# A change to a kernel

A Trainium2 kernel in raw Bass. Each change is traced through the code before it is run; then its result is given, and at the end why.

## The inputs

From the reference program:

~~~python
D_MODEL = 2048
BATCH = 1
SEQ = 256
DEPTH = 2
HEAD_DIM = 128
DN_HEADS = 6
DN_CONV = 4
DN_CHUNK = 64
POOL_WINDOWS = (2, 4, 8, 16)
POOL_GROUPS = 4
POOL_GROUP_DIM = 128
SWA_HEADS = 6
SWA_KV_HEADS = 2
SWA_WINDOW = 128
SWA_BLOCK = 128
ROPE_THETA = 10000.0
D_FF = 5632
FFN_CONV = 3
NORM_EPS = 1e-6
DN_W = DN_HEADS * HEAD_DIM
POOL_W = POOL_GROUPS * POOL_GROUP_DIM
SWA_W = SWA_HEADS * HEAD_DIM
SWA_KV_W = SWA_KV_HEADS * HEAD_DIM
MIX_W = DN_W + POOL_W + SWA_W
IN_SIZES = (3 * DN_W, DN_W, DN_HEADS, DN_HEADS, POOL_W, SWA_W, SWA_KV_W, SWA_KV_W)
IN_W = int(sum(IN_SIZES))
IN_OFFSETS = tuple(int(v) for v in np.cumsum(IN_SIZES)[:-1])
kernel_name = "hybrid_parallel_heads_deltanet_pool_swa"
_drawn_inputs = setup_inputs
def setup_inputs(seed: int = 0) -> dict:
    key = jax.random.key(seed)
    ks = jax.random.split(key, 24)
    f32 = jnp.float32
    def nrm(k, shape, scale):
        return jax.random.normal(k, shape, f32) * scale
    def gain(k, shape):
        return 1.0 + 0.02 * jax.random.normal(k, shape, f32)
    x = jax.random.normal(ks[0], (BATCH, SEQ, D_MODEL), f32)
    offs = jax.random.randint(ks[1], (BATCH, 1), 0, 1024)
    positions = (offs + jnp.arange(SEQ)[None, :]).astype(jnp.int32)
    dt = jnp.exp(jax.random.uniform(ks[2], (DEPTH, DN_HEADS), f32, math.log(1e-3), math.log(1e-1)))
    return {
        "x": x,
        "positions": positions,
        "norm_mix_pre": gain(ks[3], (DEPTH, D_MODEL)),
        "w_in": nrm(ks[4], (DEPTH, D_MODEL, IN_W), D_MODEL ** -0.5),
        "dn_conv_w": nrm(ks[5], (DEPTH, DN_CONV, 3 * DN_W), DN_CONV ** -0.5),
        "dn_a_log": jnp.log(jax.random.uniform(ks[6], (DEPTH, DN_HEADS), f32, 1.0, 16.0)),
        "dn_dt_bias": dt + jnp.log(-jnp.expm1(-dt)),
        "dn_norm_w": gain(ks[7], (DEPTH, HEAD_DIM)),
        "pool_w": nrm(ks[8], (DEPTH, POOL_GROUPS, POOL_GROUP_DIM, POOL_GROUP_DIM), POOL_GROUP_DIM ** -0.5),
        "pool_scale": gain(ks[9], (DEPTH, POOL_W)),
        "swa_sinks": nrm(ks[10], (DEPTH, SWA_HEADS), 1.0),
        "w_out": nrm(ks[11], (DEPTH, MIX_W, D_MODEL), MIX_W ** -0.5),
        "norm_mix_post": gain(ks[12], (DEPTH, D_MODEL)),
        "norm_ffn_pre": gain(ks[13], (DEPTH, D_MODEL)),
        "ffn_w_up": nrm(ks[14], (DEPTH, D_MODEL, 2 * D_FF), D_MODEL ** -0.5),
        "ffn_conv_w": nrm(ks[15], (DEPTH, FFN_CONV, 2 * D_FF), FFN_CONV ** -0.5),
        "ffn_conv_b": nrm(ks[16], (DEPTH, 2 * D_FF), 0.01),
        "ffn_w_down": nrm(ks[17], (DEPTH, D_FF, D_MODEL), D_FF ** -0.5),
        "norm_ffn_post": gain(ks[18], (DEPTH, D_MODEL)),
    }
def setup_inputs(seed=0):
    import zlib
    import numpy as np
    out = dict(_drawn_inputs(seed))
    spreads = {}
    factors = {'dn_norm_w': 3.948, 'pool_scale': 3.342, 'ffn_conv_b': 4.825, 'norm_ffn_post': 3.385}
    for name, (base, spread) in spreads.items():
        noise = np.random.default_rng([zlib.crc32(name.encode()), seed]).standard_normal(out[name].shape)
        drawn = base * np.exp(spread * noise) if base else spread * noise
        out[name] = jnp.asarray(drawn.astype(out[name].dtype))
    for name, factor in factors.items():
        out[name] = (out[name] * factor).astype(out[name].dtype)
    return out
~~~

## The kernel

This version passes the check below. Parts that the changes do not touch are left out, as marked.

~~~python
from contextlib import ExitStack
import concourse.bass as bass
import itertools
import numpy as np
from concourse import mybir
F32 = mybir.dt.float32
F32R = mybir.dt.float32r
I32 = mybir.dt.int32
ALU = mybir.AluOpType
ACT = mybir.ActivationFunctionType
AX = mybir.AxisListType
P = 128
D = 2048
T = 256
TT = T // P
KT = D // P
DEPTH = 2
# ... lines 18 to 21 left out
CH = 64
NG = 3
WINDOWS = (2, 4, 8, 16)
NPOOL = 4
# ... lines 26 to 28 left out
FT = FF // P
# ... lines 30 to 41 left out
N_IN, N_OUT, N_UP, N_DOWN = 20, KT // 2, 2 * FT // 2, FT // 2
P_IN, P_OUT, P_UP, P_DOWN = 0, N_IN, N_IN + N_OUT, N_IN + N_OUT + N_UP
PAIRS = P_DOWN + N_DOWN
SUBS = 4 * PAIRS
# ... lines 46 to 59 stand in the diff
R_FC = R_ONE
R_FB = R_FC + FFN_TAPS * 2 * FT
R_ALL = R_FB + 2 * FT
# ... lines 63 to 87 left out
def trunk(nc, a, out):
    with ExitStack() as ctx:
# ... lines 90 to 92 left out
        def sem(name):
            if name not in used:
                used[name] = ctx.enter_context(nc.semaphore(name))
            return used[name]
        x = sb("x", [P, TT, D])
        h_both = sb("h_both", [P, KT, 2, T], F32R)
        h_hi, h_lo = h_both[:, :, 0, :], h_both[:, :, 1, :]
        raw = sb("raw", [P, 2, 4096])
        w_hi = sb("w_hi", [P, 4, 1024], F32R)
        w_lo = sb("w_lo", [P, 4, 1024], F32R)
# ... lines 103 to 107 left out
        act_t = sb("act_t", [P, FT, T])
# ... lines 109 to 114 left out
        par_all = sb("par", [P, DEPTH, R_ALL])
        pool_w = sb("pool_w", [P, NPOOL, P])
# ... lines 117 to 127 left out
        ps = ctx.enter_context(nc.psum_tensor("ps", [P, 8, 512], F32))
# ... lines 129 to 133 left out
        h_tok = scr[:, 0:8, :].rearrange("p a (b n) -> p (a b n)", b=1).rearrange("p (t d) -> p t d", t=TT)
        w_post = scr[:, 8:12, :]
        squares = scr[:, 12:16, :]
        y_ab = scr[:, 16:18, :].rearrange("p a (b n) -> p a b n", b=2)
        half = scr[:, 0:2, :].rearrange("p a (b n) -> p a b n", b=2)
        summed = scr[:, 2:4, :].rearrange("p a (b n) -> p a b n", b=2)
        (q_s, k_s, v_s, z_s, qn, qd, kn, kbeg, kdec, vb, kn_t, qn_t, qd_t, e1, e2, vs, gb) = (
            scr[:, i, :] for i in range(17))
        pw, pw_t, inv, attn, u_m, w_t, o_m = q_s, k_s, v_s, qn, qd, kn, e1
# ... lines 143 to 155 left out
        w_out = a["w_out"].rearrange("l (k p) n -> l p k n", p=P)
        w_down = a["ffn_w_down"].rearrange("l (k p) n -> l p k n", p=P)
        raw_a = raw[:, :, :].rearrange("p s (k n) -> p s k n", n=256)
        raw_b = raw[:, :, :].rearrange("p s (k n) -> p s k n", n=D)
        landed = [sem("landed0"), sem("landed1")]
# ... lines 161 to 174 stand in the diff
                eng.wait_ge(sem(f"x_new{t}"), 8 * l + 4 * f - 3 + c)
# ... lines 176 to 184 stand in the diff
        def gates_act(act, l):
            act.wait_ge(sem("gate_x"), l + 1)
# ... lines 187 to 199 left out
        def swa_act(act, l, kv, more, last, begin):
            v = l * SWA_KV + kv + 1
            act.wait_ge(sem("v_turned"), v)
            act.activation(v_tok, ps[:, 2, 0:T], ACT.Copy).then_inc(sem("v_tok_ready"), 1)
# ... lines 204 to 220 left out
            last()
            more(6, 7)
# ... lines 223 to 229 stand in the diff
            hold(act, sem("dn_tapped"), l * 9 + 3 * g + (3 * ahead + 3))
            for dst, t0 in ((q_s, T_QKV), (k_s, T_QKV + DN_H), (v_s, T_QKV + 2 * DN_H)):
                act.activation(dst, act_t[:, bass.ds(2 * g + (2 * ahead + t0), 2), :].rearrange("p a n -> p (a n)"),
                               ACT.Silu).then_inc(sem("dn_silued"), 1)
        def delta_act(act, l, g, more, begin, ahead):
            v = l * NG + g + 1
            act.wait_ge(sem("qkv_turned"), 3 * v - 1)
            act.activation(e1, ps[:, 2, :], ACT.Square)
            act.activation(e2, ps[:, 3, :], ACT.Square).then_inc(sem("qk_squared"), 1)
            act.wait_ge(sem("delta_out"), v)
            hold(act, sem("evacuated"), l * A_PAIRS + 4 * g + (P_GROUP + 4 + 2))
            act.activation(z_s, act_t[:, bass.ds(2 * g + T_Z, 2), :].rearrange("p a n -> p (a n)"),
                           ACT.Silu).then_inc(sem("dn_silued"), 1)
            act.preload_act_table_set("exp_and_others")
            more(0, 1)
            for i, dst in enumerate((kn_t, qn_t, qd_t)):
                act.wait_ge(sem("normed_turned"), 3 * v - 2 + i)
                act.activation(dst, ps[:, 5 + i, :], ACT.Copy).then_inc(sem("normed_copied"), 1)
            more(2)
            act.wait_ge(sem("decay_arg"), v)
            act.activation(e1, e1, ACT.Exp, scale=-1.0)
            act.activation(e2, e2, ACT.Exp).then_inc(sem("decayed"), 1)
            more(3, 4)
            act.wait_ge(sem("n_turned"), v)
            act.activation(pw_t, ps[:, 5, :], ACT.Copy).then_inc(sem("nt_copied"), 1)
            more(5)
            begin(0)
            for k in range(5):
                act.wait_ge(sem("squared"), 5 * v - 4 + k)
                act.activation(pw, ps[:, 3, :], ACT.Copy).then_inc(sem("pw_copied"), 1)
                more(6 + k)
            begin(1)
            more(11)
            act.wait_ge(sem("uw_done"), v)
            act.activation(u_m, ps[:, 5, :], ACT.Copy).then_inc(sem("u_copied"), 1)
            act.preload_act_table_set("silu_and_others")
            more(12)
            begin(2)
            more(13)
            act.wait_ge(sem("o_done"), v)
            act.activation(o_m, ps[:, 6, :], ACT.Copy)
            act.activation(e2, ps[:, 6, :], ACT.Square).then_inc(sem("o_squared"), 1)
            more(14)
            ahead()
            more(15)
# ... lines 275 to 298 left out
        def rope_dve(dve, l, kv):
            q3 = act_t[:, T_SQ + 3 * kv:T_SQ + 3 * kv + 3, :]
            k1 = act_t[:, T_SK + kv:T_SK + kv + 1, :]
# ... lines 302 to 350 left out
        def delta_dve(dve, l, g, more, finish, taps, windowed=lambda: None):
# ... lines 352 to 367 left out
            dve.tensor_tensor(mats(kn), mats(ps[:, 3, :]), over(vec[:, 3, :]), ALU.mult).then_inc(sem("normed"), 1)
# ... lines 369 to 372 left out
            dve.tensor_tensor(mats(qn), mats(ps[:, 2, :]), over(vec[:, 4, :]), ALU.mult).then_inc(sem("normed"), 1)
            dve.tensor_tensor(vec[:, 5, :], vec[:, 4, :], EG, ALU.mult)
            dve.drain()
            dve.tensor_tensor(mats(qd), mats(ps[:, 2, :]), over(vec[:, 5, :]), ALU.mult).then_inc(sem("normed"), 1)
# ... lines 377 to 404 left out
            for k in range(5):
                if k < 4:
                    if k == 0:
                        dve.drain()
                    dve.wait_ge(sem("squared"), 5 * v - 4 + k)
# ... lines 410 to 425 left out
            for n in range(4):
# ... lines 427 to 429 left out
                dve.tensor_tensor(v_new[r, :].rearrange("p (h n) -> p h n", h=2), mats(u_m)[r, t::2, :],
                                  ps[r, 2, 0:256].rearrange("p (h n) -> p h n", h=2),
                                  ALU.subtract).then_inc(sem("v_new_ready"), 1)
# ... lines 433 to 451 left out
            dve.tensor_tensor(mats(o_m), mats(o_m), over(vec[:, 9, :]), ALU.mult).then_inc(sem("o_ready"), 1)
            more(14, 15)
# ... lines 454 to 460 stand in the diff
            gm = gate[:, 0].rearrange("p h t -> p (h t)")
            chunk0, chunk1 = (block[:, CH * c:CH * c + 1].broadcast_to([P, P]) for c in range(2))
            for i, w in enumerate((upper, block, chunk0, chunk1)):
                ins = pe.matmul(ps[:, 7, 12 * i:12 * (i + 1)], w, gm, start=True, stop=True)
            ins.then_inc(sem("gate_summed"), 1)
        def swa_pe(pe, l, kv, more):
            v = l * SWA_KV + kv + 1
            pe.wait_ge(sem("swa_out"), v)
            pe.wait_ge(sem("evacuated"), l * A_PAIRS + 5)
# ... lines 470 to 478 left out
            if kv == 0:
                hold(pe, sem("gate_exp"), l + 1)
# ... lines 481 to 488 left out
            for i in range(REP):
                bank, c = 3 + i // 2, (i % 2) * T
# ... lines 491 to 495 left out
                ins = pe.matmul(ps[:, bank, c + P:c + T], v_tok[:, P:T], pt[:, 2 * P:3 * P], start=False,
# ... lines 497 to 499 left out
        def pool_pe(pe, l):
# ... lines 501 to 507 stand in the diff
            def four(bank, w, r):
                w, r = mats(w), mats(r)
                for m in range(4):
                    ins = pe.matmul(ps[:, bank, m * P:(m + 1) * P], w[:, m, :], r[:, m, :], start=True, stop=True)
                return ins
            def turn(bank, src):
                for m in range(4):
                    ins = pe.transpose(ps[:, bank, m * P:(m + 1) * P], mats(src)[:, m, :], ident)
                return ins
            v = l * NG + g + 1
            for i, src in enumerate((q_s, k_s, v_s)):
                pe.wait_ge(sem("dn_silued"), 4 * v - 3 + i)
                turn(2 + i, src).then_inc(sem("qkv_turned"), 1)
            more(fill["turned"])
            pe.wait_ge(sem("delta_out"), v)
            for i, src in enumerate((kn, qn, qd)):
                pe.wait_ge(sem("normed"), 3 * v - 2 + i)
                turn(5 + i, src).then_inc(sem("normed_turned"), 1)
# ... lines 526 to 536 left out
            turn(5, pw).then_inc(sem("n_turned"), 1)
            more(fill["n_turned"])
            pe.wait_ge(sem("attn_ready"), v)
            for k in range(5):
# ... lines 541 to 547 left out
                ins.then_inc(sem("squared"), 1)
# ... lines 549 to 558 left out
            for n in range(4):
# ... lines 560 to 562 left out
                for h in range(2):
                    m = 2 * h + t
                    cols = slice(m * P + CH * c, m * P + CH * (c + 1))
                    ins = pe.matmul(ps[r, 2, h * P:(h + 1) * P], w_t[:, cols], state[:, h * P:(h + 1) * P],
                                    start=True, stop=True)
                ins.then_inc(sem("ws_done"), 1)
                for h in range(2):
                    m = 2 * h + t
# ... lines 571 to 578 stand in the diff
                        m = 2 * h + t
                        ins = pe.matmul(ps[:, 3, h * P:(h + 1) * P], kdec[r, m * P:(m + 1) * P],
                                        v_new[r, h * P:(h + 1) * P], start=True, stop=True)
                    ins.then_inc(sem("state_add"), 1)
                for h in range(2):
                    m = 2 * h + t
                    cols = slice(m * P + CH * c, m * P + CH * (c + 1))
                    ins = pe.matmul(ps[r, 6, m * P:(m + 1) * P], attn[r, cols], v_new[r, h * P:(h + 1) * P],
                                    start=False, stop=True, skip_group_check=True)
                if n == 3:
                    ins.then_inc(sem("o_done"), 1)
# ... lines 590 to 596 stand in the diff
                sp.dma_start(x[:, t, :], a["x"][0, t * P:(t + 1) * P, :]).then_inc(sem(f"x_in{t}"), 16)
            def pair(l, q, j, dst, src):
                sp.wait_ge(lo_done, l * SUBS + 8 * j + (4 * q + 4))
                sp.dma_start(dst, src).then_inc(landed[q % 2], 16)
# ... lines 601 to 603 left out
            def form_b(l, q, j, w, k):
                pair(l, q, j, raw_b[:, q % 2, :, :],
                     w[at(l), :, bass.ds(k, 2), :].rearrange("l p k n -> (l p) k n"))
# ... lines 607 to 609 left out
            for l in range(DEPTH):
                sp.wait_ge(sem("mixed"), l + 1)
                sp.dma_start(pool_w[:], a["pool_w"][at(l)].rearrange("l g c d -> (l c) g d")).then_inc(sem("pool_w_in"), 16)
                pair(l, 0, 0, gw[:, 0:KT * NBA].rearrange("p (k n) -> p k n", n=NBA),
                     w_in[at(l), :, :, COL_BA:COL_BA + NBA].rearrange("l p k n -> (l p) k n"))
                for i, (col, _) in enumerate(HEAD):
                    form_a(l, 1 + i, 0, w_in, col)
                with sp.Fori(0, NG) as g:
                    for i in range(4):
# ... lines 619 to 627 stand in the diff
                    form_a(l, P_UP, j, w_up, 256 * j)
                    form_a(l, P_UP + 1, j, w_up, 256 * j + FF)
                for t in range(TT):
                    sp.wait_ge(sem(f"x_new{t}"), 8 * l + 4)
# ... lines 632 to 635 left out
            for t in range(TT):
                for c in range(0, 4, 2):
                    sp.wait_ge(sem(f"x_new{t}"), 8 * DEPTH - 4 + c + 2)
                    sp.dma_start(out[0, t * P:(t + 1) * P, c * 512:(c + 2) * 512],
                                 x[:, t, c * 512:(c + 2) * 512]).then_inc(sem("stored"), 16)
            sp.wait_ge(sem("stored"), 32 * TT)
        @blk.gpsimd
        def _(pool):
            pool.memset(mhalf[:], -0.5).then_inc(sem("mhalf_set"), 1)
            pool.wait_ge(sem("mhalf_set"), 1)
            def root(dst, src, n, of, value, done):
                pool.wait_ge(sem(of), value)
                pool.tensor_tensor(dst, src, mhalf[:, 0:n], ALU.pow).then_inc(sem(done), 1)
# ... lines 649 to 652 left out
            def lo_parts(l, f):
                q = P_UP if f else 1
                for p in range(1, 4):
                    pool.wait_ge(hi_done, l * SUBS + (4 * q + p + 1))
                    pool.tensor_tensor(w_lo[:, p, :], raw[:, q % 2, p * 1024:(p + 1) * 1024],
                                       w_hi[:, p, :].bitcast(F32), ALU.subtract).then_inc(sem("lo_pool"), 1)
            def windows(l):
                hold(pool, sem("evacuated"), l * A_PAIRS + (N_IN + 2))
                hold(pool, sem("dn_silued"), 4 * NG * l + 4 * NG)
# ... lines 662 to 666 left out
                for i in range(1, NPOOL):
                    src, dst = win[i % 2], win[(i + 1) % 2]
# ... lines 669 to 692 left out
        def _(act):
            def hi(l, q, j=0):
                for s in range(4):
# ... lines 696 to 702 stand in the diff
                wait_x(act, l, f, t, c)
                if c == 0:
                    act.drain()
# ... lines 706 to 712 stand in the diff
                x_squares(l, f, 0, 0)
                x_squares(l, f, 0, 1)
                for b in range(8):
                    act.wait_ge(sem("h_turned"), 16 * l + (8 * f + b + 1))
                    for k in (2 * b, 2 * b + 1):
                        ins = act.activation(h_hi[:, k, :], turned(f, k), ACT.Copy,
                                             scale=par_all[:, l, col + k:col + k + 1])
                    ins.then_inc(sem("h_hi_done"), 1)
                    if b in later:
                        x_squares(l, f, *later[b])
# ... lines 723 to 735 stand in the diff
                    square(0, c)
                hi_next(0)
# ... lines 738 to 740 left out
                hi_next(2)
                hi_next(3)
# ... lines 743 to 748 stand in the diff
                    for i in range(2):
                        x_hi(l, base + 2 + i, j, 4 * j + (4 + 2 * i))
                        hi(l, base + 2 + i, j)
# ... lines 752 to 757 left out
            for l in range(DEPTH):
# ... lines 759 to 770 left out
                for dst, src in loads:
                    act.dma_start(dst, src).then_inc(sem("params_in"), 16)
# ... lines 773 to 776 left out
            for l in range(DEPTH):
# ... lines 778 to 781 left out
                for q in range(2, P_GROUP + 1):
                    hi(l, q)
                    if q == 2:
                        act.wait_ge(sub_used, sub_count(l, 0))
                        act.activation(gate_half[0:NBA, :], ps[0:NBA, GATE_BANK, T:2 * T],
                                       ACT.Copy).then_inc(sem("gate_half"), 1)
# ... lines 788 to 791 left out
                def more_of(q, j, part_at=ALL_PLACES):
                    def more(*places):
                        for n in (part_at[p] for p in places if p in part_at):
                            hi_part(l, q + (n + 4) // 4, j, n % 4)
                    return more
                def conv_begin(q, tile, count):
                    act.wait_ge(sem("conv_scaled"), l * 9 + count)
# ... lines 799 to 803 left out
                for kv in range(SWA_KV):
# ... lines 805 to 813 left out
                    swa_act(act, l, kv, more_of(q, 0), first_silu, begin)
                with act.Fori(0, NG - 1) as g:
# ... lines 816 to 836 stand in the diff
                def up_step(l, j, last):
                    ffn_half(l, j, 0)
                    if not last:
                        hi(l, P_UP + 2, j)
# ... lines 841 to 861 left out
        def _(dve):
            def lo(l, q, j=0):
                for s in range(4):
                    lo_part(l, q, j, s)
            def lo_part(l, q, j, s):
                dve.wait_ge(hi_done, l * SUBS + 8 * j + (4 * q + s + 1))
                dve.tensor_tensor(w_lo[:, s, :], raw[:, q % 2, s * 1024:(s + 1) * 1024],
                                  w_hi[:, s, :].bitcast(F32), ALU.subtract).then_inc(lo_done, 1)
            def mean(kind, l, f, t, ssq, ms):
# ... lines 871 to 873 left out
                dve.tensor_scalar(small[:, ms + t:ms + t + 1], small[:, ssq + 16 + t:ssq + 17 + t], 1.0 / D, EPS,
                                  ALU.mult, ALU.add).then_inc(sem(kind + "_ms"), 1)
# ... lines 876 to 878 left out
            def gate_lo(l):
                dve.wait_ge(hi_done, l * SUBS + 4)
                dve.tensor_tensor(gw_lo[:], gw[:], gw_hi[:].bitcast(F32), ALU.subtract).then_inc(lo_done, 4)
            def h_low(l, f, col, b):
                dve.wait_ge(sem("h_hi_done"), 16 * l + (8 * f + b + 1))
                for k in (2 * b, 2 * b + 1):
                    ins = dve.scalar_tensor_tensor(h_lo[:, k, :], turned(f, k),
                                                   par_all[:, l, col + k:col + k + 1],
                                                   h_hi[:, k, :].bitcast(F32),
                                                   ALU.mult, ALU.subtract)
                ins.then_inc(sem("h_lo_done"), 1)
            def inverse_rms(l, f):
                dve.wait_ge(sem("rms_spread"), 2 * l + f + 1)
                dve.tensor_copy(inv_rms[:], ps[:, RMS_BANK, 0:T])
# ... lines 893 to 899 stand in the diff
                mean("post", l, f, t, 0, 40)
# ... lines 901 to 906 left out
            def norm_in(l, f, late=lambda t, c: None):
# ... lines 908 to 915 left out
                dve.drain().then_inc(lo_done, 3)
# ... lines 917 to 932 left out
            def between(l, f):
# ... lines 934 to 942 left out
                else:
                    norm_out(l, 1, lambda s: None)
                    for t in range(TT):
                        late(t, 3)
            def x_lo(l, q, j, k, f, m):
# ... lines 948 to 953 stand in the diff
                    for i in range(2):
                        x_lo(l, base + 2 + i, j, 4 * j + (4 + 2 * i), f, 2 + i)
                        lo(l, base + 2 + i, j)
            dve.memset(gw[:], 0.0).then_inc(sem("pad_set"), 1)
            dve.memset(small[:], 0.0)
            dve.drain().then_inc(lo_done, 8)
# ... lines 960 to 986 left out
            for l in range(DEPTH):
# ... lines 988 to 993 left out
                def copy_out(q, tile, j=0):
                    dve.wait_ge(sub_used, sub_count(l, q, j))
                    dve.tensor_tensor(act_t[:, bass.ds(tile, 2), :], rows(q), inv_pair,
                                      ALU.mult).then_inc(sem("evacuated"), 1)
                for i, (_, tile) in enumerate(HEAD):
# ... lines 999 to 1002 left out
                    if i == 0:
                        dve.wait_ge(sem("gate_half"), l + 1)
                        dve.tensor_tensor(gate_rows[0:NBA, :], ps[0:NBA, GATE_BANK, 0:T], gate_half[0:NBA, :], ALU.add)
                        dve.drain().then_inc(sem("evacuated"), 1)
# ... lines 1007 to 1017 left out
                def more_of(q, j, part_at=ALL_PLACES):
                    def more(*places):
                        for n in (part_at[p] for p in places if p in part_at):
                            lo_part(l, q + (n + 4) // 4, j, n % 4)
                    return more
                def conv_scale(q, j):
                    dve.wait_ge(sub_used, sub_count(l, q, j))
                    dve.tensor_tensor(scaled[:, q % 2], rows(q), inv_pair, ALU.mult).then_inc(sem("evacuated"), 1)
# ... lines 1026 to 1037 left out
                for kv in range(SWA_KV):
                    q = P_GROUP + 2 * kv
                    def finish(i):
# ... lines 1041 to 1048 left out
                hold(dve, sem("gate_exp"), l + 1)
                with dve.Fori(0, NG - 1) as g:
                    def finish(i):
# ... lines 1052 to 1054 left out
                        else:
                            copy_out(q, 2 * g + (T_Z + 2), 2 * g)
                    def taps(i):
                        conv_taps(P_GROUP + 4 + i, 2 * g, 2 * g + (DN_H * i + 2), 3 * g + (4 + i))
                    delta_dve(dve, l, g, more_of(P_GROUP + 4, 2 * g), finish, taps)
                def finish(i):
                    if i in (0, 2):
                        copy_out(P_POOL + i // 2, T_POOL + i)
                def windowed():
                    dve.wait_ge(sem("pool_sums"), l + 1)
                    for g in range(NPOOL):
                        w = win[(g + 1) % 2][:, g, 16:]
# ... lines 1067 to 1086 stand in the diff
                    dve.drain()
                    for i in range(2):
                        dve.tensor_scalar(y_ab[:, ab, i, :], summed[:, ab, i, :],
                                          par_all[:, l, bass.ds(2 * j + (R_FC + 2 * 2 * FT + ab * FT + i), 1)],
# ... lines 1091 to 1126 left out
        def _(pe):
            def three(dst, w, wl, xs, xl, start):
                pe.matmul(dst, w, xs, start=start, stop=False, skip_group_check=True)
                pe.matmul(dst, w, xl, start=False, stop=False, skip_group_check=True)
                return pe.matmul(dst, wl, xs, start=False, stop=True, skip_group_check=True)
# ... lines 1132 to 1149 left out
            def part_up(l, q, j, n, s):
                if s == 0:
                    pe.wait_ge(sem("evacuated"), l * A_PAIRS + 2 * j + (n + 1))
                pe.wait_ge(lo_done, l * SUBS + 8 * j + (4 * q + s + 9))
# ... lines 1154 to 1158 left out
                ins.then_inc(sub_used, 1)
# ... lines 1160 to 1166 left out
            def half_a(l, q, j, n, s, half):
                if half == 0:
                    if s == 0:
                        pe.wait_ge(sem("evacuated"), l * A_PAIRS + 2 * j + (n + 1))
                    pe.wait_ge(lo_done, l * SUBS + 8 * j + (4 * q + s + 9))
                for kk in (2 * half, 2 * half + 1):
                    ins = both_tiles(q, s, kk)
                if half == 1:
                    ins.then_inc(sub_used, 1)
            def h_ready(l, f, b):
                hold(pe, sem("h_lo_done"), 16 * l + (8 * f + b + 1))
            def turn(l, f, c):
                for t in range(TT):
                    wait_x(pe, l, f, t, c)
                    for k in range(4 * c, 4 * c + 4):
                        ins = pe.transpose(turned(f, k)[:, t * P:(t + 1) * P], x[:, t, k * P:(k + 1) * P], ident)
                        if t == 1 and k % 2 == 1:
                            ins.then_inc(sem("h_turned"), 1)
            def first_in(l):
                turn(l, 0, 0)
                turn(l, 0, 1)
                pe.wait_ge(sem("evacuated"), l * A_PAIRS + 2)
                for s in range(4):
                    if s == 0:
                        pe.wait_ge(lo_done, l * SUBS + 13)
# ... lines 1192 to 1197 left out
                    ins.then_inc(sub_used, 1)
                    if s < 2:
                        turn(l, 0, s + 2)
            def first_up(l):
                turn(l, 1, 0)
                turn(l, 1, 1)
                pe.wait_ge(sem("evacuated"), l * A_PAIRS + (N_IN + 1))
                for s in range(4):
                    if s == 0:
                        pe.wait_ge(lo_done, l * SUBS + (4 * P_UP + 9))
# ... lines 1208 to 1224 left out
                    ins.then_inc(sub_used, 1)
# ... lines 1226 to 1233 left out
            def gate_pair(l):
                pe.wait_ge(lo_done, l * SUBS + 12)
# ... lines 1236 to 1241 left out
                ins.then_inc(sub_used, 4)
            def gate_turn(l):
                pe.wait_ge(sem("evacuated"), l * A_PAIRS + 4)
                for t in range(TT):
                    ins = pe.transpose(ps[:, 7, 64 + t * NBA:64 + (t + 1) * NBA],
                                       gate_rows[0:NBA, t * P:(t + 1) * P], ident[0:NBA, 0:NBA])
                ins.then_inc(sem("gates_turned"), 1)
# ... lines 1249 to 1257 stand in the diff
                    k = 2 * (q % 2) + s // 2
# ... lines 1259 to 1268 stand in the diff
                    tok = slice(t * P, (t + 1) * P)
                    for s in range(4):
                        if t == 0:
# ... lines 1272 to 1278 stand in the diff
                                ins.then_inc(sem("bank_done"), 1)
                        if t == 1:
                            ins.then_inc(sub_used, 1)
            def form_b(l, base, n, f):
                for i in range(2):
                    pair_b(l, base + i, 0, i, f, i == 0)
                with pe.Fori(0, n // 2 - 2) as j:
                    for i in range(2):
                        pair_b(l, base + 2 + i, j, 2 + i, f, False)
                pair_b(l, base + 2, n // 2 - 2, 2, f, False)
                pair_b_last(l, base + 3, n // 2 - 2, 3, f)
            pe.nop().then_inc(sub_used, 4)
# ... lines 1291 to 1298 left out
            for l in range(DEPTH):
# ... lines 1300 to 1308 left out
                def more_of(q, j, halves):
                    left = iter(range(halves))
                    def more(count):
                        for n in itertools.islice(left, count):
                            half_a(l, q + n // 8, j, q + n // 8, n // 2 % 4, n % 2)
                    return more
                for kv in range(SWA_KV):
# ... lines 1316 to 1323 stand in the diff
                    if s == 1:
                        spread_rms(l, 1)
                with pe.Fori(0, N_UP // 2 - 1) as j:
                    pair_a(l, P_UP + 2, j, N_IN + 2)
# ... lines 1328 to 1350 left out
~~~

## The check

Each version is built for the chip and then run in the instruction-level simulator with its race detector on. The run must end, and the outputs must be finite and agree with the reference within bounds. A version can fail by a data race, a semaphore race, a deadlock, NaN or inf, wrong values, a read of memory that it has not written, or a refusal by the build. The simulator fills memory that was never written with NaN and refuses most reads of bytes that still belong to an earlier tile. The race detector takes semaphore waits and drains, with what follows from them, as order. Queue order serves between TensorE's matmuls and transposes, except in the row-tile case below; on another engine it does not order a compute instruction's write after an earlier compute instruction's read, whatever the distance. It also counts as data races, when nothing orders them, two engines on one PSUM bank and 32-partition quadrant, reads included; two matmuls from different row tiles of one tiling mode into one bank and quadrant; and two Pool instructions in which different Q7 cores both read or both write the same 16 partitions, the cores being counted from each operand's start partition. A wait on an engine's compute instruction covers its earlier compute instructions. Most reads of SBUF or PSUM bytes last written under another tensor's name are refused, padding included.

## Change 1, to the kernel above

~~~diff
--- before.py
+++ after.py
@@ -46,14 +46,24 @@
 HEAD = [(COL_SK, 40), (COL_SV, 42), (COL_SQ, 0), (COL_SQ + 256, 2), (COL_SQ + 512, 4)]
 P_GROUP, P_POOL = 6, 18
 T_SQ, T_POOL, T_DN, T_QKV, T_Z, T_SK, T_SV = 0, 6, 10, 16, 34, 40, 42
-OUT_ROWS = [10, 12, 14, 6, 8, 0, 2, 4]
+OUT_TILES = [T_SQ, T_SQ + 2, T_SQ + 4, T_DN, T_DN + 2, T_POOL, T_POOL + 2, T_DN + 4]
+OUT_ROWS = [10, 12, 14, 0, 2, 6, 8, 4]
+EARLY = 5
+OUT_SUBS = ([("c2", x) for x in range(EARLY)]
+            + [(kind, x) for x in range(EARLY) for kind in ("k0", "k1", "c3")]
+            + [(kind, x) for x in range(EARLY, 8) for kind in ("k0", "k1", "c2", "c3")])
+X_FREE = [0, 0, 1, 1, 2]
+X_ACT = {7: 0, 8: 1, 9: 2, 10: 3, 11: 4}
+X_DVE = {6: 0, 7: 1, 8: 2, 9: 3, 10: 4}
+BANKS = (((2, 3, 0, 4), (6, 7, 1, 5)), ((1, 5, 0, 2), (6, 7, 3, 4)))
+TURNED = ((1, 5, 0, 2, 6, 7, 3, 4), (0, 2, 3, 4, 1, 5, 6, 7))
 ALL_PLACES = {n: n for n in range(16)}
 FILL_SWA = dict(scores=8, turned=4, out=4)
-FILL_FULL = dict(turned=8, normed=2, products=2, n_turned=1, squared=(2, 2, 1, 2, 2), inverse=2, uw=2, first_state=2,
-                 out=4)
-FILL_LAST = dict(turned=6, normed=1, products=1, n_turned=1, squared=(1, 1, 1, 1, 2), inverse=1, uw=0, first_state=0,
-                 out=0)
-FEW_PLACES = {0: 0, 1: 1, 3: 2, 4: 3, 6: 4, 8: 5, 10: 6, 11: 7}
+FILL_FULL = dict(turned=8, normed=2, products=2, n_turned=1, squared=(2, 2, 1, 2, 2), inverse=2, uw=2, states=(2, 1, 1),
+                 out=2)
+FILL_LAST = dict(turned=8, normed=1, products=1, n_turned=1, squared=(1, 1, 1, 1, 1), inverse=1, uw=1, states=(2, 2, 2),
+                 out=2)
+FEW_PLACES = {0: 0, 1: 1, 3: 2, 4: 3, 6: 4, 8: 5, 10: 6, 11: 7, 12: 8, 13: 9, 14: 10, 15: 11}
 R_PRE, R_FFN, R_DNC, R_PS = 0, KT, 2 * KT, 2 * KT + DN_TAPS * DN_TILES
 R_DNW = R_PS + NPOOL
 R_ONE = R_DNW + 1
@@ -161,14 +171,20 @@
         hi_done, lo_done, sub_used = sem("hi_done"), sem("lo_done"), sem("sub_used")
         def at(l):
             return slice(l, l + 1)
+        def landed_by(l, q, j=0):
+            extra = 48 * min(max((q - P_OUT) // 2 + 1, 0), N_OUT // 2)
+            return l * (PAIRS // 2 * 16 + 48 * (N_OUT // 2)) + 16 * j + 16 * (q // 2 + 1) + extra
+        def out_sub(u):
+            kind, xp = OUT_SUBS[u]
+            return P_OUT + u // 4, u % 4, kind, xp
         def hold(eng, s, value):
             eng.wait_ge(s, value)
             eng.sem_inc(sem("passed"), 1)
         blk = ctx.enter_context(nc.Block())
-        def bank_of(t, c):
-            return 4 * t + (c + 2) % 4
+        def bank_of(f, t, c):
+            return BANKS[f][t][c]
         def up_bank(ab, i):
-            return 4 * (ab % 2) + i
+            return 3 * (ab % 2) + (1 if ab % 2 else 2) * i
         GATE_BANK, RMS_BANK = 2, 6
         def wait_x(eng, l, f, t, c):
             if l > 0 or f > 0:
@@ -176,9 +192,11 @@
             elif c == 0:
                 eng.wait_ge(sem(f"x_in{t}"), 16)
         def turned(f, k):
-            b = k // 2
-            b, n = (1 - b if f == 0 and b < 2 else b), k % 2 * T
+            b, n = TURNED[f][k // 2], k % 2 * T
             return ps[:, b, n:n + T]
+        def up_pair(ab, n):
+            b, step = up_bank(ab, 0), 1 if ab % 2 else 2
+            return ps[:, b:b + step + 1:step, n:n + T]
         A_PAIRS = N_IN + N_UP
         def sub_count(l, q, j=0):
             return l * SUBS + (8 if q == 1 else 12 if q == 0 else 8 * j + (4 * q + 8))
@@ -223,7 +241,7 @@
         def pool_act(act, l):
             act.wait_ge(sem("pool_mixed"), l + 1)
             for g in range(NPOOL):
-                ins = act.activation(act_t[:, T_POOL + g, :], ps[:, g // 2, (g % 2) * T:(g % 2 + 1) * T],
+                ins = act.activation(act_t[:, T_POOL + g, :], ps[:, 4 + g // 2, (g % 2) * T:(g % 2 + 1) * T],
                                      ACT.Copy, scale=par_all[:, l, R_PS + g:R_PS + g + 1])
             ins.then_inc(sem("pool_out"), 1)
         def silu_qkv(act, l, g, ahead=0):
@@ -454,7 +472,7 @@
             finish(3)
             dve.wait_ge(sem("o_turned"), v)
             dve.scalar_tensor_tensor(act_t[:, bass.ds(2 * g + T_DN, 2), :].rearrange("p a n -> p (a n)"),
-                                     ps[:, 5, :], par_all[:, l, R_DNW:R_DNW + 1], z_s, ALU.mult, ALU.mult)
+                                     ps[:, 7, :], par_all[:, l, R_DNW:R_DNW + 1], z_s, ALU.mult, ALU.mult)
             dve.drain().then_inc(sem("delta_out"), 1)
         def gates_pe(pe, l):
             pe.wait_ge(sem("gate_g_ready"), l + 1)
@@ -501,7 +519,7 @@
             pe.wait_ge(sem("pooled"), l + 1)
             pe.wait_ge(sem("pool_w_in"), 16 * (l + 1))
             for g in range(NPOOL):
-                ins = pe.matmul(ps[:, g // 2, (g % 2) * T:(g % 2 + 1) * T], pool_w[:, g, :],
+                ins = pe.matmul(ps[:, 4 + g // 2, (g % 2) * T:(g % 2 + 1) * T], pool_w[:, g, :],
                                 win[(g + 1) % 2][:, g, 16:], start=True, stop=True)
             ins.then_inc(sem("pool_mixed"), 1)
         def delta_pe(pe, l, g, more, fill, tail=lambda: None):
@@ -571,8 +589,8 @@
                     cols = slice(m * P + CH * c, m * P + CH * (c + 1))
                     pe.matmul(ps[r, 6, m * P:(m + 1) * P], qd_t[:, cols], state[:, h * P:(h + 1) * P],
                               start=h == 0, stop=False, skip_group_check=True)
-                if n == 0:
-                    more(fill["first_state"])
+                if n < 3:
+                    more(fill["states"][n])
                 hold(pe, sem("v_new_ready"), 4 * v - 3 + n)
                 if n < 3:
                     for h in range(2):
@@ -590,7 +608,7 @@
             more(fill["out"])
             tail()
             pe.wait_ge(sem("o_ready"), v)
-            turn(5, o_m).then_inc(sem("o_turned"), 1)
+            turn(7, o_m).then_inc(sem("o_turned"), 1)
         @blk.sync
         def _(sp):
             for t in range(TT):
@@ -619,9 +637,18 @@
                         form_a(l, P_GROUP + i, 2 * g, w_in, 256 * g + DN_H * HD * i)
                 form_a(l, P_POOL, 0, w_in, COL_POOL)
                 form_a(l, P_POOL + 1, 0, w_in, COL_POOL + 256)
-                for i, k in enumerate(OUT_ROWS):
-                    with sp.Fori(0, 1) as j:
-                        form_b(l, P_OUT + i, 0, w_out, j + k)
+                for u in range(4 * N_OUT):
+                    q, p, kind, xp = out_sub(u)
+                    if p == 0:
+                        sp.wait_ge(lo_done, l * SUBS + (4 * q + 4))
+                    row, to = OUT_ROWS[xp], raw[:, q % 2, p * 1024:(p + 1) * 1024]
+                    if kind[0] == "k":
+                        row += int(kind[1])
+                        sp.dma_start(to, w_out[l, :, row, 0:1024]).then_inc(landed[q % 2], 16)
+                    else:
+                        c = int(kind[1]) * 512
+                        sp.dma_start(to.rearrange("p (k n) -> p k n", k=2),
+                                     w_out[l, :, row:row + 2, c:c + 512]).then_inc(landed[q % 2], 16)
                 sp.wait_ge(sem("mixed"), l + 2)
                 post_weights(l, "norm_mix_post")
                 with sp.Fori(0, N_UP // 2) as j:
@@ -696,7 +723,7 @@
                     hi_part(l, q, j, s)
             def hi_part(l, q, j, s):
                 if s == 0:
-                    act.wait_ge(landed[q % 2], l * (PAIRS // 2 * 16) + 16 * j + 16 * (q // 2 + 1))
+                    act.wait_ge(landed[q % 2], landed_by(l, q, j))
                 act.wait_ge(sub_used, l * SUBS + 8 * j + (s + 1 if q == 1 else s + 5 if q == 2 else 4 * q + s + 1))
                 act.activation(w_hi[:, s, :], raw[:, q % 2, s * 1024:(s + 1) * 1024], ACT.Copy).then_inc(hi_done, 1)
             def x_squares(l, f, t, c):
@@ -706,7 +733,7 @@
                 act.activation(squares[:, c, :], x[:, t, c * 512:(c + 1) * 512], ACT.Square,
                                accum_out=small[:, 8 + 4 * t + c:9 + 4 * t + c]).then_inc(sem("pre_sq"), 1)
             def gate_hi(l):
-                act.wait_ge(landed[0], l * (PAIRS // 2 * 16) + 16)
+                act.wait_ge(landed[0], landed_by(l, 0))
                 act.activation(gw_hi[:], gw[:], ACT.Copy).then_inc(hi_done, 4)
             def pre_norm(l, f, col):
                 later = {2: (0, 2), 3: (0, 3), 4: (1, 0), 5: (1, 1), 6: (1, 2), 7: (1, 3)}
@@ -723,13 +750,13 @@
             def post_norm(l, f, hi_next):
                 q_last = P_DOWN + N_DOWN - 1 if f else P_OUT + N_OUT - 1
                 def square(t, c):
-                    if t == 1 and c % 2 == 1:
-                        act.wait_ge(sub_used, sub_count(l, q_last) - (3 - c) // 2)
+                    if t == 1 and (c % 2 == 1 if f else c > 0):
+                        act.wait_ge(sub_used, sub_count(l, q_last) - ((3 - c) // 2 if f else 3 - c))
                     else:
-                        act.wait_ge(sem("bank_done"), 6 * (2 * l + f) + (c + 1 if t == 0 else 5 + c // 2))
+                        act.wait_ge(sem("bank_done"), 11 * l + 5 * f + (c + 1 if t == 0 else 5 + c // 2))
                     if c == 0:
                         act.drain()
-                    bank = bank_of(t, c)
+                    bank = bank_of(f, t, c)
                     act.activation(squares[:, c, :], ps[:, bank, :], ACT.Square,
                                    accum_out=small[:, 4 * t + c:4 * t + c + 1]).then_inc(sem("post_sq"), 1)
                 for c in range(4):
@@ -743,6 +770,9 @@
             def x_hi(l, q, j, k, subs=None):
                 act.wait_ge(sub_used, l * SUBS + 8 * j + (4 * q if subs is None else subs + 4))
                 act.activation(h_hi[:, 2 * (q % 2):2 * (q % 2) + 2, :], act_t[:, bass.ds(k, 2), :],
+                               ACT.Copy).then_inc(sem("x_hi_done"), 1)
+            def out_x_hi(l, xp):
+                act.activation(h_hi[:, 2 * xp:2 * xp + 2, :], act_t[:, OUT_TILES[xp]:OUT_TILES[xp] + 2, :],
                                ACT.Copy).then_inc(sem("x_hi_done"), 1)
             def form_b(l, base, n):
                 with act.Fori(0, n // 2 - 1) as j:
@@ -816,21 +846,32 @@
                     def begin(i):
                         conv_begin(P_GROUP + 4 + i, 2 * g + (DN_H * i + 2), 3 * g + (4 + i))
                     delta_act(act, l, g, more_of(P_GROUP + 4, 2 * g), begin, lambda: silu_qkv(act, l, g, 1))
-                def first_x():
-                    for i in range(2):
-                        x_hi(l, P_OUT + i, 0, 2 * i, 4 * P_OUT)
-                delta_act(act, l, NG - 1, more_of(P_POOL, 0, FEW_PLACES), lambda i: None, first_x)
+                def more_last(*places):
+                    for place in places:
+                        if place in FEW_PLACES:
+                            n = FEW_PLACES[place]
+                            hi_part(l, P_POOL + (n + 4) // 4, 0, n % 4)
+                        if place in X_ACT:
+                            xp = X_ACT[place]
+                            act.wait_ge(sub_used, l * SUBS + 4 * (P_POOL + 1) + 5 + X_FREE[xp])
+                            out_x_hi(l, xp)
+                delta_act(act, l, NG - 1, more_last, lambda i: None, lambda: None)
                 pool_act(act, l)
-                hi(l, P_OUT + 1)
-                act.wait_ge(sem("mixed"), l + 2)
-                form_b(l, P_OUT, N_OUT)
+                act.drain()
+                out_x_hi(l, EARLY)
+                out_x_hi(l, EARLY + 1)
+                for u in range(8, 4 * N_OUT):
+                    q, p, _, _ = out_sub(u)
+                    hi_part(l, q, 0, p)
+                    if u == 16:
+                        act.wait_ge(sem("mixed"), l + 2)
+                        out_x_hi(l, EARLY + 2)
                 post_norm(l, 0, lambda s: hi_part(l, P_UP, 0, s))
                 pre_norm(l, 1, R_FFN)
                 hi(l, P_UP + 1)
                 def ffn_half(l, j, ab):
                     act.wait_ge(sub_used, sub_count(l, P_UP + ab, j))
-                    b = up_bank(ab, 0)
-                    act.activation(half[:, ab], ps[:, b:b + 2, T:2 * T], ACT.Copy).then_inc(sem("half_out"), 1)
+                    act.activation(half[:, ab], up_pair(ab, T), ACT.Copy).then_inc(sem("half_out"), 1)
                 def silu(l, j):
                     act.wait_ge(sem("gate_tapped"), l * (FT // 2) + j + 1)
                     act.activation(y_ab[:, 0, :, :], y_ab[:, 0, :, :], ACT.Silu).then_inc(sem("silued"), 1)
@@ -893,7 +934,7 @@
                 dve.drain()
             def weigh(l, f, t, c):
                 dve.wait_ge(sem("post_sq"), 16 * l + (8 * f + 4 * t + c + 1))
-                dve.tensor_tensor(h_tok[:, t, c * 512:(c + 1) * 512], ps[:, bank_of(t, c), :], w_post[:, c, :],
+                dve.tensor_tensor(h_tok[:, t, c * 512:(c + 1) * 512], ps[:, bank_of(f, t, c), :], w_post[:, c, :],
                                   ALU.mult)
             def post_mean(l, f, t):
                 dve.wait_ge(sem("post_sq"), 16 * l + (8 * f + 4 * t + 4))
@@ -948,6 +989,11 @@
                 dve.wait_ge(sem("x_hi_done"), l * (N_OUT + N_DOWN) + f * N_OUT + 2 * j + (m + 1))
                 sl = slice(2 * (q % 2), 2 * (q % 2) + 2)
                 dve.tensor_tensor(h_lo[:, sl, :], act_t[:, bass.ds(k, 2), :], h_hi[:, sl, :].bitcast(F32),
+                                  ALU.subtract).then_inc(sem("x_lo_done"), 1)
+            def out_x_lo(l, xp):
+                dve.wait_ge(sem("x_hi_done"), l * (N_OUT + N_DOWN) + xp + 1)
+                sl = slice(2 * xp, 2 * xp + 2)
+                dve.tensor_tensor(h_lo[:, sl, :], act_t[:, OUT_TILES[xp]:OUT_TILES[xp] + 2, :], h_hi[:, sl, :].bitcast(F32),
                                   ALU.subtract).then_inc(sem("x_lo_done"), 1)
             def form_b(l, base, n, f):
                 with dve.Fori(0, n // 2 - 1) as j:
@@ -1067,20 +1113,30 @@
                         dve.scalar_tensor_tensor(w, w, 1.0 / WINDOWS[g], act_t[:, T_POOL + g, :], ALU.mult,
                                                  ALU.subtract)
                     dve.drain().then_inc(sem("pooled"), 1)
-                delta_dve(dve, l, NG - 1, more_of(P_POOL, 0, FEW_PLACES), finish, lambda i: None, windowed)
-                for i in range(2):
-                    x_lo(l, P_OUT + i, 0, 2 * i, 0, i)
-                lo(l, P_OUT + 1)
-                hold(dve, sem("pool_out"), l + 1)
-                dve.drain().then_inc(sem("mixed"), 1)
-                form_b(l, P_OUT, N_OUT, 0)
+                def more_last(*places):
+                    for place in places:
+                        if place in FEW_PLACES:
+                            n = FEW_PLACES[place]
+                            lo_part(l, P_POOL + (n + 4) // 4, 0, n % 4)
+                        if place in X_DVE:
+                            out_x_lo(l, X_DVE[place])
+                delta_dve(dve, l, NG - 1, more_last, finish, lambda i: None, windowed)
+                out_x_lo(l, EARLY)
+                out_x_lo(l, EARLY + 1)
+                for u in range(8, 4 * N_OUT):
+                    q, p, _, _ = out_sub(u)
+                    lo_part(l, q, 0, p)
+                    if u == 9:
+                        hold(dve, sem("pool_out"), l + 1)
+                        dve.drain().then_inc(sem("mixed"), 1)
+                    if u == 16:
+                        out_x_lo(l, EARLY + 2)
                 between(l, 0)
                 lo(l, P_UP + 1)
                 inverse_rms(l, 1)
                 def taps(l, j, ab):
                     dve.wait_ge(sem("half_out"), l * N_UP + 2 * j + (ab + 1))
-                    b = up_bank(ab, 0)
-                    dve.tensor_tensor(summed[:, ab], ps[:, b:b + 2, 0:T], half[:, ab],
+                    dve.tensor_tensor(summed[:, ab], up_pair(ab, 0), half[:, ab],
                                       ALU.add).then_inc(sem("evacuated"), 1)
                     dve.drain()
                     dve.tensor_tensor(summed[:, ab], summed[:, ab], inv_pair, ALU.mult)
@@ -1249,9 +1305,6 @@
             def pair_b(l, q, j, m, f, first):
                 pe.wait_ge(sem("x_lo_done"), l * (N_OUT + N_DOWN) + f * N_OUT + 2 * j + (m + 1))
                 for s in range(4):
-                    if first and f == 0 and s == 1:
-                        hold(pe, sem("pool_out"), l + 1)
-                        hold(pe, sem("delta_out"), l * NG + NG + 1)
                     if first and f == 1 and s == 1:
                         hold(pe, sem("evacuated"), l * A_PAIRS + (N_IN + N_UP + 2))
                     pe.wait_ge(lo_done, l * SUBS + 8 * j + (4 * q + s + 9))
@@ -1259,10 +1312,61 @@
                     for t in range(TT):
                         tok = slice(t * P, (t + 1) * P)
                         for c in range(2):
-                            dst = ps[:, bank_of(t, 2 * (s % 2) + c), :]
+                            dst = ps[:, bank_of(1, t, 2 * (s % 2) + c), :]
                             w, wl = (v[:, s, 512 * c:512 * (c + 1)] for v in (w_hi, w_lo))
                             ins = three(dst, h_hi[:, k, tok], h_lo[:, k, tok], w, wl, first and s < 2)
                     ins.then_inc(sub_used, 1)
+            def out_tile(l, u, t, k, c, at_c):
+                _, s, kind, xp = out_sub(u)
+                tok, cols = slice(t * P, (t + 1) * P), slice(512 * at_c, 512 * (at_c + 1))
+                return three(ps[:, bank_of(0, t, c), :], h_hi[:, 2 * xp + k, tok], h_lo[:, 2 * xp + k, tok],
+                             w_hi[:, s, cols], w_lo[:, s, cols], xp == 0 and k == 0)
+            def out_half(l, u, k):
+                q, s, kind, xp = out_sub(u)
+                if k == 0:
+                    pe.wait_ge(sem("x_lo_done"), l * (N_OUT + N_DOWN) + xp + 1)
+                    pe.wait_ge(lo_done, l * SUBS + (4 * q + s + 9))
+                for t in range(TT):
+                    ins = out_tile(l, u, t, k, int(kind[1]), k)
+                if k == 1:
+                    ins.then_inc(sub_used, 1)
+            def out_rest(l):
+                for u in range(EARLY, 4 * N_OUT - 4):
+                    q, s, kind, xp = out_sub(u)
+                    if kind[0] == "c":
+                        if u == EARLY + 2:
+                            hold(pe, sem("pool_out"), l + 1)
+                        for k in range(2):
+                            out_half(l, u, k)
+                        continue
+                    pe.wait_ge(sem("x_lo_done"), l * (N_OUT + N_DOWN) + xp + 1)
+                    pe.wait_ge(lo_done, l * SUBS + (4 * q + s + 9))
+                    for t in range(TT):
+                        for c in range(2):
+                            if u == EARLY and t == 1 and c == 1:
+                                hold(pe, sem("delta_out"), l * NG + NG + 1)
+                            ins = out_tile(l, u, t, int(kind[1]), c, c)
+                    ins.then_inc(sub_used, 1)
+            def out_last(l):
+                q = P_OUT + N_OUT - 1
+                pe.wait_ge(sem("x_lo_done"), l * (N_OUT + N_DOWN) + N_OUT)
+                for t in range(TT):
+                    for s in range(4):
+                        u = 4 * N_OUT - 4 + s
+                        kind = OUT_SUBS[u][0]
+                        if t == 0:
+                            pe.wait_ge(lo_done, l * SUBS + (4 * q + s + 9))
+                        for i in range(2):
+                            if kind[0] == "k":
+                                ins = out_tile(l, u, t, s, i, i)
+                                if s == 1 and (t == 0 or i == 0):
+                                    ins.then_inc(sem("bank_done"), 1)
+                            else:
+                                ins = out_tile(l, u, t, i, s, i)
+                                if t == 0 and i == 1:
+                                    ins.then_inc(sem("bank_done"), 1)
+                        if t == 1:
+                            ins.then_inc(sub_used, 1)
             def pair_b_last(l, q, j, m, f):
                 pe.wait_ge(sem("x_lo_done"), l * (N_OUT + N_DOWN) + f * N_OUT + 2 * j + (m + 1))
                 for t in range(TT):
@@ -1272,7 +1376,7 @@
                             pe.wait_ge(lo_done, l * SUBS + 8 * j + (4 * q + s + 9))
                         k = 2 * (q % 2) + s // 2
                         for c in range(2):
-                            dst = ps[:, bank_of(t, 2 * (s % 2) + c), :]
+                            dst = ps[:, bank_of(1, t, 2 * (s % 2) + c), :]
                             w, wl = (v[:, s, 512 * c:512 * (c + 1)] for v in (w_hi, w_lo))
                             ins = three(dst, h_hi[:, k, tok], h_lo[:, k, tok], w, wl, False)
                             if s >= 2 and (t == 0 or c == 0):
@@ -1316,8 +1420,18 @@
                     swa_pe(pe, l, kv, more_of(P_GROUP + 2 * kv, 0, 16))
                 with pe.Fori(0, NG - 1) as g:
                     delta_pe(pe, l, g, more_of(P_GROUP + 4, 2 * g, 32), FILL_FULL)
-                delta_pe(pe, l, NG - 1, more_of(P_POOL, 0, 16), FILL_LAST, lambda: pool_pe(pe, l))
-                form_b(l, P_OUT, N_OUT, 0)
+                def more_last():
+                    left = iter(range(16 + 2 * EARLY))
+                    def more(count):
+                        for n in itertools.islice(left, count):
+                            if n < 16:
+                                half_a(l, P_POOL + n // 8, 0, P_POOL + n // 8, n // 2 % 4, n % 2)
+                            else:
+                                out_half(l, (n - 16) // 2, n % 2)
+                    return more
+                delta_pe(pe, l, NG - 1, more_last(), FILL_LAST, lambda: pool_pe(pe, l))
+                out_rest(l)
+                out_last(l)
                 first_up(l)
                 for s in range(4):
                     part_up(l, P_UP + 1, 0, N_IN + 1, s)
~~~

### Trace

1. The hunks in order.
- Constants: `OUT_TILES`, `OUT_ROWS`, `OUT_SUBS`, `X_FREE`, `X_ACT`, `X_DVE`, `BANKS`, `TURNED`, fills, `FEW_PLACES`.
- Helpers: `landed_by`, `out_sub`, `bank_of(f,t,c)`, `up_bank`, `turned`, `up_pair`.
- Pool mix PSUM: banks 0, 1 become 4, 5. `o_m` turn: bank 5 becomes 7.
- `delta_pe`: `states` fills at n = 0, 1, 2.
- SP: four DMAs per out pair on `landed[q % 2]`.
- ACT: landed waits, `post_norm` counts, `out_x_hi`, `more_last`, loop over u.
- DVE: `weigh` banks, `out_x_lo`, `more_last`, `mixed` at u = 9, `taps` through `up_pair`.
- PE: `pair_b` holds removed; `out_tile`, `out_half`, `out_rest`, `out_last`; `more_last` of 26 items.

2. Does the landed count hold? `FT` is 44, so `PAIRS` = 20+8+44+22 = 94, or 47 pairs per parity. Each of four out pairs per parity adds 64 instead of 16, so 48 extra. `landed_by` gives 0 extra for q = 19 ((-1)//2+1 = 0), 48 for q = 20 and 21, 192 for q ≥ 26. The layer step is 47*16+192 = 944. A pair's four DMAs share a semaphore, but ACT waits for the full 64, and the next pair of that parity is issued only after `lo_done >= 4q+4`, which is the last low part of pair q-2 (4(q-2)+3+9). The Trainium skill warns about partial fills from two DMAs on one semaphore; waiting for the whole sum closes that.

3. Shapes and coverage. `OUT_SUBS` has 5+15+12 = 32 entries, each xp having k0, k1, c2, c3 once. A "c" DMA lands [128,2,512], and `out_half` reads columns 512*k. A "k" DMA lands [128,1024], read at 512*c. Tiles 0,2,4,10,12,6,8,14 meet rows 10,12,14,0,2,6,8,4: window heads at 10, delta heads at 0, pool at 6. These match the mix layout.

4. Is `h_hi` overwritten while pair 19 still reads it? Sub s of a form-A pair reads tiles 4s to 4s+3. xp 0, 1 lie in sub 0, xp 2, 3 in sub 1, xp 4 in sub 2, as `X_FREE` says. ACT waits `4 * (P_POOL + 1) + 5 + X_FREE[xp]`, the count when that sub is used. DVE writes `h_lo` only after `x_hi_done`, so it is covered. xp 5 and 6 come after `o_done`, by which time pair 19 is complete. Closed.

5. Are the x tiles final when read early? xp 3, 4 are delta tiles of g = 0, 1. `delta_act` for g = 2 waits `delta_out >= l*3+3`, which includes g = 1 given the one initial increment implied by g = 0 waiting for 1. The lines writing the window-head tiles are left out.

6. The PE fill schedule of the last delta. `FILL_LAST` gives turned 8 (n = 0..7, pair 18), normed n = 8, products 9, n_turned 10, squared 11..15. That finishes pair 19. Inverse is then n = 16, `out_half(l, 0, 0)`; uw is n = 17, u = 0 with k = 1; the states take n = 18..23; out takes 24, 25. The total is 26, matching `16 + 2 * EARLY`.

7. Which banks does n = 16 write? Kind "c2" gives `bank_of(0,0,2)` = 0 and `bank_of(0,1,2)` = 1. At xp 0, k 0, `three(..., start=True)` overwrites both. Form-A pairs alternate two banks: PE waits `evacuated >= n+1` before pair n, and `windows` takes N_IN+2 as all evacuated, so the base is 2. Delta uses banks 2 to 7 (`turn(2 + i, ...)`, `turn(5 + i, ...)`, bank 6 for o). The body of `rows` is left out, but that leaves banks 0 and 1, so pairs 18 and 19 sit there.

8. Who empties pair 19, and does n = 16 wait for it? DVE does, in the last `finish`: `copy_out(P_POOL + i // 2, ...)` at i = 2. It waits for all of pair 19 in `sub_used`, then reads `rows(q)` and increments `evacuated`. `out_half` waits only for `x_lo_done >= ... + 1` and `lo_done >= l*SUBS + 4*20 + 9`. The last `evacuated` wait on PE is in `half_a` for pair 19, at 20, which covers pairs up to 17.

9. Could those two waits imply `finish(2)`? Both are met by DVE place 6 (`X_DVE[6]` = 0, `FEW_PLACES[6]` = 4). In the looped delta, place 6 makes the low part of pair index (6+4)//4 = 2, s = 2. By the index of `taps` and `begin`, `finish(2)` there handles pair index 2 and needs all its subs used, hence this low part first. Place 6 therefore precedes `finish(2)` on DVE, and the last delta runs the same function. The two waits do not cover the copy.

10. Could an unseen PE wait (lines 549-558) before the inverse fill cover it? In `FILL_FULL` the count before inverse is 8+2+2+1+9 = 22, so inverse issues n = 22, 23 and completes pair index 2. `finish(2)` in the loop cannot pass before n = 23. A DVE signal raised after `finish(2)` and waited on before the inverse fill would deadlock the loop, which passed with the same numbers there. So any earlier PE wait is on something before `finish(2)`, and the same code serves the last delta. This rests on the fills being used in the order listed.

11. Consequence: n = 16 follows n = 15 on PE while DVE is still to read pair 19 from bank 1, or is reading it. Nothing orders that VectorE read before the TensorE write. The Trainium skill says TensorE writing a bank and quadrant that VectorE reads is a collision, with no arbitration. The start=True write would also replace pool data. The former order came from `pool_pe` waiting `pooled`, behind `windows` holding on `evacuated` N_IN+2; in this version `tail()` runs after the early halves.

12. Deadlock check of the places. ACT place 12 (pair 21, s = 0) needs u = 0 used, which the uw fill gives. Place 13 needs u = 1, given by the first state fill before the `v_new_ready` hold. Places 14 and 15 come after `o_done`, when u = 2, 3 are used. DVE place 6 waits for ACT place 7, which needs the second squaring; the DVE lines placing it are left out, so only a mild doubt remains.

13. Other banks. `pool_pe` at 4, 5 follows the delta's use of 5 for u, since `u_copied` precedes the state work. `out_rest` guards bank 4 at u = 7 by `pool_out`, and bank 7 at u = 5, t = 1, c = 1 by `delta_out`. Bank 5 first comes with c3, behind `pool_out`. `up_pair` gives banks 0, 2 and 3, 4, consistent with `up_bank`. `bank_done` for the out phase is 4 at t = 0 plus 1, against 11l+5f: 5 plus 6 per layer. Closed.

14. Weighing: counts, layouts and operand reuse hold. The unguarded access is the first early out matmul on bank 1 against the evacuation of pair 19. It comes in layer 0, and the missing order does not depend on timing. The forecast is a data race on that PSUM bank; wrong values would be its effect, and a deadlock of the places is the smaller alternative.

Verdict before the run: it fails with a data race (chance of passing: 14 in 100).

### Result

The version failed with a data race.

~~~text
PsumBankConflict: PSUM bank conflict (core 0): DVE READ(ps) and the earlier PE WRITE(ps) both use PSUM bank 1, partitions 0-31, and nothing orders them: the earlier instruction is PE instruction #2348 and engine DVE is only synchronized with PE instructions through #2342.
Prior Instruction I-7133 :  PE Matmult out=[dt.float32@ps_set+512:[[4096, 128], [1, 512]]] in=[dt.float32r@w_hi_set+512:[[4096, 128], [1, 512]], dt.float32r@h_both_set+896:[[8192, 128], [1, 128]]] start_tensor_calc=False stop_tensor_calc=True tile_size=(128, 128) tile_position=(0, 0)  update:S[sub_used]++1
Current Instruction I-3121 : DVE TensorTensor wait:S[sub_used]>=84 out=[dt.float32@act_t_set+2048:[[11264, 128], [1, 512]]] in=[dt.float32@ps_set+512:[[4096, 128], [1, 512]], dt.float32@inv_rms_set:[[256, 128], [0, 2], [1, 256]]] op=AluOpType.mult  update:S[evacuated]++1
~~~

## Trying a fix

Step 11 found it: the DVE wait `sub_used>=84` is `copy_out` of pair 19, and PE #2348, at `w_hi_set+512` and `h_both_set+896`, ends `out_half(l, 0, 1)` in bank 1. The copy needs PE through #2342, likely `uw_done`, so both halves must follow it, behind `evacuated`.

~~~diff
--- before.py
+++ after.py
@@ -62,5 +62,5 @@
 FILL_FULL = dict(turned=8, normed=2, products=2, n_turned=1, squared=(2, 2, 1, 2, 2), inverse=2, uw=2, states=(2, 1, 1),
                  out=2)
-FILL_LAST = dict(turned=8, normed=1, products=1, n_turned=1, squared=(1, 1, 1, 1, 1), inverse=1, uw=1, states=(2, 2, 2),
+FILL_LAST = dict(turned=8, normed=1, products=1, n_turned=1, squared=(1, 1, 1, 1, 1), inverse=0, uw=2, states=(2, 2, 2),
                  out=2)
 FEW_PLACES = {0: 0, 1: 1, 3: 2, 4: 3, 6: 4, 8: 5, 10: 6, 11: 7, 12: 8, 13: 9, 14: 10, 15: 11}
@@ -1428,4 +1428,6 @@
                                 half_a(l, P_POOL + n // 8, 0, P_POOL + n // 8, n // 2 % 4, n % 2)
                             else:
+                                if n == 16:
+                                    hold(pe, sem("evacuated"), l * A_PAIRS + (N_IN + 2))
                                 out_half(l, (n - 16) // 2, n % 2)
                     return more
~~~

The hold at N_IN + 2 covers the copies of pairs 18 and 19 before either bank is overwritten. The fills still total 26, and u = 0 is complete before ACT place 12 needs to finish. The main risk is a deadlock if `finish(2)` needs PE work after the uw fill; its knowledge only through #2342 speaks against that. Later bank changes in the second layer or the FFN could still hide a second fault. Chance of passing: 77 in 100.

The patched version passed the check.

The run bears out the order that the hold supplies and that no deadlock follows; it was not run on a chip. The patch cures the fault, giving up item 16's overlap at the inverse fill. The hold could also stand in `out_half` at `u` = 0. Item 16 comes before #2342 on PE and the copy is ordered after it, so a hold in front of item 16 at the inverse fill could not be met; hence the first hunk. Naming `uw_done` guessed at left-out lines. Neither hunk was tested alone.

## Why change 1 failed

The deciding rule is the check's own: two engines on one PSUM bank and quadrant need an order. Before the change, the whole out projection stood behind `pool_pe` and its wait for `pooled`.

A chip is harmed too. The Trainium skill says that colliding reads mostly get wrong data. Moreover item 16 starts with `start=True` on bank 1. Item 17 is six matmuls that end at #2348, so item 16 lies within the PE work through #2342, which is ordered before the copy, and pool values are overwritten before they are read.

The trace in hindsight. The forecast was right, and steps 7 to 11 decided it. The sums 94, 944, 22 and 26 recount correctly. One refinement to step 14: it names "the first early out matmul on bank 1", while the message names the last matmul of item 17. Item 16 is already ordered before the copy, on the wrong side. The result settles step 7's inference that pair 19 sits in bank 1, and step 10's doubt about left-out lines 549-558: no wait there protected the copy. Steps 5, 12 and 13 lean partly on left-out lines. The deadlock doubt of step 12 was not met before the race, and the patched version, which keeps those places, passed.

To carry over. When matmuls of a later phase are moved up as fill work, find for each PSUM bank they start the last evacuation of its old contents, and check that a PE wait follows from that copy, not merely from operand readiness.
